# Sliding-window attention of the second block: semaphore offsets for the value product and the output transpose

A Trainium2 kernel in raw Bass, reviewed for correctness before it was run.

## The reference

~~~python
import math
import jax, jax.numpy as jnp
from jax import lax
import numpy as np
D_MODEL = 1024
BATCH = 1
SEQ = 1024
DEPTH = 1
CHUNK = 64
Q_BLOCK = 128
PLE_DIM = 256
D_FF = 4 * D_MODEL
EPS = 1e-6
GLA_HEADS = 4
GLA_DK = D_MODEL // 16
GLA_DV = D_MODEL // 8
GLA_GATE_RANK = 16
GLA_TAU = 16.0
GLA_WIDTH = GLA_HEADS * GLA_DV
MLA_HEADS = 8
MLA_NOPE = 64
MLA_ROPE = 32
MLA_V = 64
MLA_QK = MLA_NOPE + MLA_ROPE
MLA_Q_RANK = 256
MLA_KV_RANK = 128
MLA_WIDTH = MLA_HEADS * MLA_V
ROPE_THETA = 10000.0
D_MIX = GLA_WIDTH + MLA_WIDTH
IN_SPLITS = (GLA_HEADS * GLA_DK, GLA_HEADS * GLA_DK, GLA_WIDTH, GLA_GATE_RANK,
             GLA_WIDTH, MLA_Q_RANK, MLA_KV_RANK, MLA_ROPE)
D_IN = (GLA_HEADS * GLA_DK * 2 + GLA_WIDTH * 2 + GLA_GATE_RANK
        + MLA_Q_RANK + MLA_KV_RANK + MLA_ROPE)
def rms_norm(x, g):
    xf = x.astype(jnp.float32)
    y = xf * lax.rsqrt(jnp.mean(xf * xf, axis=-1, keepdims=True) + EPS)
    return (y * g.astype(jnp.float32)).astype(x.dtype)
def split_cols(t, sizes):
    out, start = [], 0
    for s in sizes:
        out.append(t[..., start:start + s])
        start += s
    return out
def rope_cos_sin(positions):
    inv_freq = ROPE_THETA ** (-jnp.arange(0, MLA_ROPE, 2, dtype=jnp.float32) / MLA_ROPE)
    ang = positions.astype(jnp.float32)[..., None] * inv_freq
    return jnp.cos(ang)[:, :, None, :], jnp.sin(ang)[:, :, None, :]
def apply_rope(x, cos, sin):
    half = x.shape[-1] // 2
    x1, x2 = x[..., :half], x[..., half:]
    c, s = cos.astype(x.dtype), sin.astype(x.dtype)
    return jnp.concatenate([x1 * c - x2 * s, x2 * c + x1 * s], axis=-1)
def gla_chunked(q, k, v, log_a):
    out_dtype = v.dtype
    B, S, H, DK = q.shape
    DV = v.shape[-1]
    NC = S // CHUNK
    def to_chunks(t):
        return t.astype(jnp.float32).reshape(B, NC, CHUNK, H, -1).transpose(1, 0, 3, 2, 4)
    qc, kc, vc, gc = to_chunks(q), to_chunks(k), to_chunks(v), to_chunks(log_a)
    causal = jnp.tril(jnp.ones((CHUNK, CHUNK), dtype=bool))[:, :, None]
    def step(state, inp):
        qi, ki, vi, gi = inp
        b = jnp.cumsum(gi, axis=2)
        b_last = b[:, :, -1:, :]
        o_inter = jnp.einsum('bhtk,bhkv->bhtv', qi * jnp.exp(b), state)
        diff = b[:, :, :, None, :] - b[:, :, None, :, :]
        decay = jnp.exp(jnp.where(causal, diff, -jnp.inf))
        scores = jnp.einsum('bhtk,bhsk,bhtsk->bhts', qi, ki, decay)
        o_intra = jnp.einsum('bhts,bhsv->bhtv', scores, vi)
        k_dec = ki * jnp.exp(b_last - b)
        state = state * jnp.exp(b_last[:, :, 0, :, None]) + jnp.einsum('bhsk,bhsv->bhkv', k_dec, vi)
        return state, o_inter + o_intra
    state0 = jnp.zeros((B, H, DK, DV), dtype=jnp.float32)
    _, oc = lax.scan(step, state0, (qc, kc, vc, gc))
    return oc.transpose(1, 0, 3, 2, 4).reshape(B, S, H, DV).astype(out_dtype)
def mla_attention(q, k, v):
    S = q.shape[1]
    scale = 1.0 / math.sqrt(MLA_QK)
    outs = []
    for blk in range(S // Q_BLOCK):
        qs, qe = blk * Q_BLOCK, (blk + 1) * Q_BLOCK
        qb, kb, vb = q[:, qs:qe], k[:, :qe], v[:, :qe]
        logits = jnp.einsum('bqhd,bkhd->bhqk', qb, kb).astype(jnp.float32) * scale
        q_chunk = (jnp.arange(qs, qe) // CHUNK)[:, None]
        k_chunk = (jnp.arange(qe) // CHUNK)[None, :]
        logits = jnp.where(k_chunk <= q_chunk, logits, -jnp.inf)
        probs = jax.nn.softmax(logits, axis=-1).astype(vb.dtype)
        outs.append(jnp.einsum('bhqk,bkhd->bqhd', probs, vb))
    return jnp.concatenate(outs, axis=1)
def first_inputs(seed: int = 0) -> dict:
    key = jax.random.key(seed)
    ks = jax.random.split(key, 24)
    f32 = jnp.float32
    def w(k, shape, fan_in):
        return jax.random.normal(k, shape, f32) * (fan_in ** -0.5)
    def gain(k, shape):
        return 1.0 + 0.1 * jax.random.normal(k, shape, f32)
    x = jax.random.normal(ks[0], (BATCH, SEQ, D_MODEL), f32)
    p = jax.random.normal(ks[1], (DEPTH, BATCH, SEQ, PLE_DIM), f32)
    offset = jax.random.randint(ks[2], (BATCH,), 0, 64, dtype=jnp.int32) * CHUNK
    positions = (offset[:, None] + jnp.arange(SEQ, dtype=jnp.int32)[None, :]).astype(jnp.int32)
    return {
        "x": x,
        "p": p,
        "positions": positions,
        "attn_norm": gain(ks[3], (DEPTH, D_MODEL)),
        "w_in": w(ks[4], (DEPTH, D_MODEL, D_IN), D_MODEL),
        "gla_gate_w2": w(ks[5], (DEPTH, GLA_GATE_RANK, GLA_HEADS * GLA_DK), GLA_GATE_RANK),
        "gla_gate_b": 0.1 * jax.random.normal(ks[6], (DEPTH, GLA_HEADS * GLA_DK), f32),
        "gla_out_norm": gain(ks[7], (DEPTH, GLA_DV)),
        "mla_q_norm": gain(ks[8], (DEPTH, MLA_Q_RANK)),
        "mla_w_uq": w(ks[9], (DEPTH, MLA_Q_RANK, MLA_HEADS * MLA_QK), MLA_Q_RANK),
        "mla_kv_norm": gain(ks[10], (DEPTH, MLA_KV_RANK)),
        "mla_w_ukv": w(ks[11], (DEPTH, MLA_KV_RANK, MLA_HEADS * (MLA_NOPE + MLA_V)), MLA_KV_RANK),
        "qk_norm_q": gain(ks[12], (DEPTH, MLA_QK)),
        "qk_norm_k": gain(ks[13], (DEPTH, MLA_QK)),
        "w_out": w(ks[14], (DEPTH, D_MIX, D_MODEL), D_MIX),
        "mlp_norm": gain(ks[15], (DEPTH, D_MODEL)),
        "w_mlp_up": w(ks[16], (DEPTH, D_MODEL, D_FF), D_MODEL),
        "w_mlp_down": w(ks[17], (DEPTH, D_FF, D_MODEL), D_FF),
        "ple_norm": gain(ks[18], (DEPTH, D_MODEL)),
        "w_ple_gate": w(ks[19], (DEPTH, D_MODEL, D_MODEL), D_MODEL),
        "b_ple_gate": 0.1 * jax.random.normal(ks[20], (DEPTH, D_MODEL), f32),
        "w_ple_proj": w(ks[21], (DEPTH, PLE_DIM, D_MODEL), PLE_DIM),
    }
def first_block(x, p, positions, attn_norm, w_in, gla_gate_w2, gla_gate_b, gla_out_norm,
              mla_q_norm, mla_w_uq, mla_kv_norm, mla_w_ukv, qk_norm_q, qk_norm_k,
              w_out, mlp_norm, w_mlp_up, w_mlp_down, ple_norm, w_ple_gate, b_ple_gate,
              w_ple_proj):
    B, S, _ = x.shape
    cos, sin = rope_cos_sin(positions)
    h = x
    for i in range(DEPTH):
        n = rms_norm(h, attn_norm[i])
        z = n @ w_in[i]
        gq, gk, gv, g_low, g_r, c_q, c_kv, k_r = split_cols(z, IN_SPLITS)
        q_g = gq.reshape(B, S, GLA_HEADS, GLA_DK) * (GLA_DK ** -0.5)
        k_g = gk.reshape(B, S, GLA_HEADS, GLA_DK)
        v_g = gv.reshape(B, S, GLA_HEADS, GLA_DV)
        log_a = jax.nn.log_sigmoid((g_low @ gla_gate_w2[i] + gla_gate_b[i]).astype(jnp.float32)) / GLA_TAU
        log_a = log_a.reshape(B, S, GLA_HEADS, GLA_DK)
        o_g = gla_chunked(q_g, k_g, v_g, log_a)
        o_g = rms_norm(o_g, gla_out_norm[i]).reshape(B, S, GLA_WIDTH) * jax.nn.silu(g_r)
        q_m = (rms_norm(c_q, mla_q_norm[i]) @ mla_w_uq[i]).reshape(B, S, MLA_HEADS, MLA_QK)
        kv = (rms_norm(c_kv, mla_kv_norm[i]) @ mla_w_ukv[i]).reshape(B, S, MLA_HEADS, MLA_NOPE + MLA_V)
        k_nope, v_m = kv[..., :MLA_NOPE], kv[..., MLA_NOPE:]
        k_rope = jnp.broadcast_to(k_r[:, :, None, :], (B, S, MLA_HEADS, MLA_ROPE))
        k_m = jnp.concatenate([k_nope, k_rope], axis=-1)
        q_m = rms_norm(q_m, qk_norm_q[i])
        k_m = rms_norm(k_m, qk_norm_k[i])
        q_m = jnp.concatenate([q_m[..., :MLA_NOPE], apply_rope(q_m[..., MLA_NOPE:], cos, sin)], axis=-1)
        k_m = jnp.concatenate([k_m[..., :MLA_NOPE], apply_rope(k_m[..., MLA_NOPE:], cos, sin)], axis=-1)
        o_m = mla_attention(q_m, k_m, v_m).reshape(B, S, MLA_WIDTH)
        h = h + jnp.concatenate([o_g, o_m], axis=-1) @ w_out[i]
        m = rms_norm(h, mlp_norm[i])
        h = h + jnp.square(jax.nn.relu(m @ w_mlp_up[i])) @ w_mlp_down[i]
        gate = jax.nn.sigmoid(rms_norm(h, ple_norm[i]) @ w_ple_gate[i] + b_ple_gate[i])
        h = h + (p[i] @ w_ple_proj[i]) * gate
    return h
POOL_WINDOWS = (2, 4, 8, 16)
N_POOL_GROUPS = len(POOL_WINDOWS)
POOL_WIDTH = D_MODEL // 2
POOL_GC = POOL_WIDTH // N_POOL_GROUPS
HEAD_DIM = 64
N_Q_HEADS = (D_MODEL // 2) // HEAD_DIM
N_KV_HEADS = 2
GROUP = N_Q_HEADS // N_KV_HEADS
ATTN_WIDTH = N_Q_HEADS * HEAD_DIM
KV_WIDTH = N_KV_HEADS * HEAD_DIM
WINDOW = 128
BLOCK = 128
NEG_INF = -1e30
ROPE_THETA_2 = 500000.0
ROT_DIM = HEAD_DIM // 4
N_BRANCHES = 2
GATE_WIDTH = N_BRANCHES * D_MODEL
IN_SPLITS_2 = (POOL_WIDTH, POOL_WIDTH + ATTN_WIDTH, POOL_WIDTH + ATTN_WIDTH + KV_WIDTH,
             POOL_WIDTH + ATTN_WIDTH + 2 * KV_WIDTH)
IN_WIDTH = POOL_WIDTH + ATTN_WIDTH + 2 * KV_WIDTH + GATE_WIDTH
D_FF_2 = 4 * D_MODEL
def _rmsnorm(x, g):
    xf = x.astype(jnp.float32)
    r = lax.rsqrt(jnp.mean(xf * xf, axis=-1, keepdims=True) + EPS)
    return (xf * r * g.astype(jnp.float32)).astype(x.dtype)
def _partial_rotary(t, cos, sin):
    half = ROT_DIM // 2
    t1 = t[..., :half]
    t2 = t[..., half:ROT_DIM]
    c = cos[None, :, None, :].astype(t.dtype)
    s = sin[None, :, None, :].astype(t.dtype)
    return jnp.concatenate([t1 * c - t2 * s, t2 * c + t1 * s, t[..., ROT_DIM:]], axis=-1)
def _multiscale_pool(u, w_pool, pool_scale):
    B, S, _ = u.shape
    uf = u.astype(jnp.float32)
    cs = jnp.pad(jnp.cumsum(uf, axis=1), ((0, 0), (1, 0), (0, 0)))
    t = jnp.arange(S)
    pooled = []
    for gi, w in enumerate(POOL_WINDOWS):
        c = cs[..., gi * POOL_GC:(gi + 1) * POOL_GC]
        upper = c[:, 1:]
        lower = jnp.pad(c[:, :S + 1 - w], ((0, 0), (w - 1, 0), (0, 0)))
        count = jnp.minimum(t + 1, w).astype(jnp.float32)[None, :, None]
        pooled.append((upper - lower) / count)
    pooled = jnp.stack(pooled, axis=2)
    diff = (pooled - uf.reshape(B, S, N_POOL_GROUPS, POOL_GC)).astype(u.dtype)
    mixed = jnp.einsum('bsgc,gcd->bsgd', diff, w_pool)
    return mixed.reshape(B, S, POOL_WIDTH) * pool_scale
def _sliding_window_sink_attention(q, k, v, sinks):
    B, S = q.shape[0], q.shape[1]
    nb = S // BLOCK
    qb = q.reshape(B, nb, BLOCK, N_KV_HEADS, GROUP, HEAD_DIM)
    def with_prev(t):
        tb = t.reshape(B, nb, BLOCK, N_KV_HEADS, HEAD_DIM)
        prev = jnp.pad(tb[:, :-1], ((0, 0), (1, 0), (0, 0), (0, 0), (0, 0)))
        return jnp.concatenate([prev, tb], axis=2)
    kk = with_prev(k)
    vv = with_prev(v)
    scale = HEAD_DIM ** -0.5
    s = jnp.einsum('bnqhgd,bnkhd->bnhgqk', qb, kk).astype(jnp.float32) * scale
    qi = jnp.arange(BLOCK)[:, None]
    kj = jnp.arange(2 * BLOCK)[None, :]
    rel = qi + BLOCK - kj
    band = (rel >= 0) & (rel < WINDOW)
    has_prev = (jnp.arange(nb) > 0)[:, None, None] | (kj >= BLOCK)[None]
    valid = band[None] & has_prev
    s = jnp.where(valid[None, :, None, None], s, NEG_INF)
    sink = jnp.broadcast_to(sinks.astype(jnp.float32).reshape(1, 1, N_KV_HEADS, GROUP, 1, 1),
                            s.shape[:-1] + (1,))
    p = jax.nn.softmax(jnp.concatenate([s, sink], axis=-1), axis=-1)[..., :-1]
    o = jnp.einsum('bnhgqk,bnkhd->bnqhgd', p.astype(v.dtype), vv)
    return o.reshape(B, S, ATTN_WIDTH)
def second_inputs(seed: int = 0) -> dict:
    key = jax.random.key(seed)
    ks = jax.random.split(key, 16)
    nrm = jax.random.normal
    f32 = jnp.float32
    def gain(k):
        return 1.0 + 0.1 * nrm(k, (DEPTH, D_MODEL), f32)
    return {
        "x": nrm(ks[0], (BATCH, SEQ, D_MODEL), f32),
        "g_mix_pre": gain(ks[1]),
        "w_in": nrm(ks[2], (DEPTH, D_MODEL, IN_WIDTH), f32) * D_MODEL ** -0.5,
        "b_in": 0.02 * nrm(ks[3], (DEPTH, IN_WIDTH), f32),
        "w_pool": nrm(ks[4], (DEPTH, N_POOL_GROUPS, POOL_GC, POOL_GC), f32) * POOL_GC ** -0.5,
        "pool_scale": 1.0 + 0.1 * nrm(ks[5], (DEPTH, POOL_WIDTH), f32),
        "attn_sinks": 0.5 * nrm(ks[6], (DEPTH, N_Q_HEADS), f32),
        "w_branch_pool": nrm(ks[7], (DEPTH, POOL_WIDTH, D_MODEL), f32) * POOL_WIDTH ** -0.5,
        "w_branch_attn": nrm(ks[8], (DEPTH, ATTN_WIDTH, D_MODEL), f32) * ATTN_WIDTH ** -0.5,
        "w_out": nrm(ks[9], (DEPTH, D_MODEL, D_MODEL), f32) * D_MODEL ** -0.5,
        "g_mix_post": gain(ks[10]),
        "g_mlp_pre": gain(ks[11]),
        "w_up": nrm(ks[12], (DEPTH, D_MODEL, D_FF_2), f32) * D_MODEL ** -0.5,
        "w_down": nrm(ks[13], (DEPTH, D_FF_2, D_MODEL), f32) * D_FF_2 ** -0.5,
        "g_mlp_post": gain(ks[14]),
    }
def second_block(x, g_mix_pre, w_in, b_in, w_pool, pool_scale, attn_sinks, w_branch_pool,
              w_branch_attn, w_out, g_mix_post, g_mlp_pre, w_up, w_down, g_mlp_post):
    B, S, _ = x.shape
    pos = jnp.arange(S, dtype=jnp.float32)
    inv_freq = ROPE_THETA_2 ** (-jnp.arange(0, ROT_DIM, 2, dtype=jnp.float32) / ROT_DIM)
    ang = pos[:, None] * inv_freq[None, :]
    cos, sin = jnp.cos(ang), jnp.sin(ang)
    for l in range(DEPTH):
        h = _rmsnorm(x, g_mix_pre[l])
        proj = jnp.einsum('bsd,de->bse', h, w_in[l]) + b_in[l]
        u_pool, q, k, v, gates = jnp.split(proj, IN_SPLITS_2, axis=-1)
        y_pool = _multiscale_pool(u_pool, w_pool[l], pool_scale[l])
        q = _partial_rotary(q.reshape(B, S, N_Q_HEADS, HEAD_DIM), cos, sin)
        k = _partial_rotary(k.reshape(B, S, N_KV_HEADS, HEAD_DIM), cos, sin)
        v = v.reshape(B, S, N_KV_HEADS, HEAD_DIM)
        y_attn = _sliding_window_sink_attention(
            q.reshape(B, S, N_KV_HEADS, GROUP, HEAD_DIM), k, v, attn_sinks[l])
        g = jax.nn.sigmoid(gates.astype(jnp.float32)).astype(x.dtype)
        g_pool, g_attn = g[..., :D_MODEL], g[..., D_MODEL:]
        merged = (g_pool * jnp.einsum('bsc,cd->bsd', y_pool, w_branch_pool[l])
                  + g_attn * jnp.einsum('bsc,cd->bsd', y_attn, w_branch_attn[l]))
        mix = jnp.einsum('bsd,de->bse', merged, w_out[l])
        x = x + _rmsnorm(mix, g_mix_post[l])
        h2 = _rmsnorm(x, g_mlp_pre[l])
        ff = jnp.einsum('bsf,fd->bsd',
                        jnp.square(jax.nn.relu(jnp.einsum('bsd,df->bsf', h2, w_up[l]))), w_down[l])
        x = x + _rmsnorm(ff, g_mlp_post[l])
    return x
def setup_inputs(seed=0):
    out = dict(first_inputs(seed))
    for name, value in second_inputs(seed + 1).items():
        if name != "x":
            out[name + "_2"] = value
    return out
def reference(
    x, p, positions, attn_norm, w_in, gla_gate_w2, gla_gate_b, gla_out_norm, mla_q_norm,
    mla_w_uq, mla_kv_norm, mla_w_ukv, qk_norm_q, qk_norm_k, w_out, mlp_norm, w_mlp_up,
    w_mlp_down, ple_norm, w_ple_gate, b_ple_gate, w_ple_proj, g_mix_pre_2, w_in_2, b_in_2,
    w_pool_2, pool_scale_2, attn_sinks_2, w_branch_pool_2, w_branch_attn_2, w_out_2,
    g_mix_post_2, g_mlp_pre_2, w_up_2, w_down_2, g_mlp_post_2,
):
    x = first_block(
        x, p, positions, attn_norm, w_in, gla_gate_w2, gla_gate_b, gla_out_norm, mla_q_norm,
        mla_w_uq, mla_kv_norm, mla_w_ukv, qk_norm_q, qk_norm_k, w_out, mlp_norm, w_mlp_up,
        w_mlp_down, ple_norm, w_ple_gate, b_ple_gate, w_ple_proj,
    )
    return second_block(
        x, g_mix_pre_2, w_in_2, b_in_2, w_pool_2, pool_scale_2, attn_sinks_2, w_branch_pool_2,
        w_branch_attn_2, w_out_2, g_mix_post_2, g_mlp_pre_2, w_up_2, w_down_2, g_mlp_post_2,
    )
_drawn_inputs = setup_inputs
def setup_inputs(seed=0):
    import zlib
    import numpy as np
    out = dict(_drawn_inputs(seed))
    spreads = {}
    factors = {'gla_gate_b': 2.89,
     'mla_q_norm': 6.879,
     'mla_kv_norm': 3.632,
     'qk_norm_q': 6.492,
     'qk_norm_k': 6.408,
     'ple_norm': 14.731,
     'b_ple_gate': 14.937,
     'b_in_2': 4.556,
     'attn_sinks_2': 8.0,
     'gla_gate_w2': 3.274,
     'gla_out_norm': 3.25}
    for name, (base, spread) in spreads.items():
        noise = np.random.default_rng([zlib.crc32(name.encode()), seed]).standard_normal(out[name].shape)
        drawn = base * np.exp(spread * noise) if base else spread * noise
        out[name] = __import__('jax').numpy.asarray(drawn.astype(out[name].dtype))
    for name, factor in factors.items():
        out[name] = (out[name] * factor).astype(out[name].dtype)
    return out
~~~

## The kernel before

This version passed the check below.

Parts that the change does not touch are left out, as marked.

~~~python
import math
from contextlib import ExitStack
import concourse.bass as bass
import numpy as np
from concourse import mybir
F32 = mybir.dt.float32
F32R = mybir.dt.float32r
I32 = mybir.dt.int32
ACT = mybir.ActivationFunctionType
ALU = mybir.AluOpType
AX_X = mybir.AxisListType.X
P = 128
S = 1024
D = 1024
DT = D // P
HALF = 512
WIN = S // P
EPS = 1e-6
CHUNK = 64
GH, GDK, GDV, GRANK = 4, 64, 128, 16
NCH = S // CHUNK
MH, NOPE, ROPE, QKD = 8, 64, 32, 96
LEVELS = [32, 16, 8, 4, 2, 1]
PIECES = [(qt, c0, min((qt + 1) * P - c0, HALF)) for qt in range(WIN) for c0 in range(0, (qt + 1) * P, HALF)]
PIECES_T = [(half, kt, max(half * HALF, kt * P), (half + 1) * HALF - max(half * HALF, kt * P))
            for half in range(2) for kt in range(4 * half + 4)]
HD, NQ, NKV = 64, 8, 2
POOL_W = (2, 4, 8, 16)
NEG = -1e30
# ... lines 30 to 33 left out
C_ATTN, C_MLP, C_PLE, C_BPLE, C_MIXPRE, C_MIXPOST, C_MLPPRE, C_MLPPOST = range(0, 64, 8)
C_BIN, C_POOLS, C_GATEB, C_GOUT, C_QN, C_KVN, C_QKQ, C_QKK, C_SINK = 64, 90, 94, 96, 97, 99, 100, 101, 102
NCOL = 110
def build(nc, t):
    ctx = ExitStack()
    with ctx:
        base = (nc.sbuf_base + 31) // 32 * 32
        nc.bump_sbuf(int(207.75 * 1024) + base - nc.sbuf_base)
        def at(name, shape, kb, dt=F32):
            return nc.alloc_sbuf_tensor_at(name, shape, dt, offset=base + int(kb * 1024))
        def sem(name):
            return ctx.enter_context(nc.semaphore(name))
        XB, PB, QB_, WB, TB, RB, CB = 0, 32, 96, 160, 184, 192, 204
        X = at("X", [P, DT, S], XB)
# ... lines 48 to 51 left out
        T = at("T", [P, 2, S], TB)
        R = at("R", [P, S], RB)
# ... lines 54 to 63 left out
        Z = at("Z", [P, 16, S], QB_)
        VT = at("VT", [P, WIN, 512], XB)
        Bc, E = at("Bc", [P, 2, S], XB + 16), at("E", [P, 2, S], XB + 24)
        KE = [at("KE0", [P, 2, S], TB), at("KE1", [P, 2, S], QB_ + 32)]
        QE = [at("QE0", [P, S], QB_ + 40), at("QE1", [P, S], QB_ + 44)]
# ... lines 69 to 72 left out
        SC = at("SC", [P, 2, 2, WIN, P], PB)
        ST8 = at("ST8", [P, 2, NCH, P], PB + 16)
        KDT = at("KDT", [P, WIN, 256], PB + 32)
        QX = at("QX", [P, 2, S], PB + 40)
        SQG = at("SQG", [P, 2, S], PB + 48)
# ... lines 78 to 80 left out
        LSQ = at("LSQ", [P, 3, S], XB)
        LRT = at("LRT", [P, 2, S], XB + 16)
        QK = at("QK", [P, 2, 2, S], XB)
        SQ = at("SQ", [P, 2, S], XB + 16)
        SW = at("SW", [P, 2, S], XB + 24)
        RR = at("RR", [P, 2, S], PB)
        CT, SN = at("CT", [P, S], PB + 8), at("SN", [P, S], PB + 12)
        PT = at("PT", [P, 4, HALF], PB + 32)
        VA = at("VA", [P, 2, WIN, P], PB + 40)
# ... lines 90 to 116 left out
        ps = ctx.enter_context(nc.psum_tensor("ps", [P, 8, HALF], F32))
# ... lines 118 to 135 left out
        m = {n: sem("mla_" + n) for n in (
            "w0", "w1", "wv", "misc", "consts", "stat", "r", "lat", "angle", "sin", "job", "jev", "sq", "rr", "nrm",
            "swap", "swn", "rope", "scores", "corner", "red", "mx", "st", "exp", "pv", "inv", "ofree", "krot", "ln")}
        s = {n: sem("swa_" + n) for n in (
            "consts", "z", "pool", "ptmp", "pmm", "y", "vtr", "vtc", "zero", "swap", "rope", "swn", "blk", "qk", "sc", "mx",
            "exp", "den", "tra", "tca", "pv", "on", "otr", "otc", "spill", "sig", "mrg", "mt", "sqsum", "scaled")}
        fin, x2_spilled = sem("fin"), sem("x2_spilled")
        def bc(ap, shape):
# ... lines 144 to 151 left out
        def tile(ap, n):
            return ap[:, n, :] if isinstance(n, int) else ap[:, bass.ds(n, 1), :].rearrange("p a b -> p (a b)")
        def stream(eng, b0, n, body, n0=0, begun=0):
            with eng.Fori(begun, n // 2) as i:
# ... lines 156 to 168 left out
        def _(sp):
            def load(b, turn, n, slot):
                if not (isinstance(b, int) and b < 2):
                    sp.wait_ge(w_lo_done, b - 1)
                sp.dma_start(w_stage[:, slot, :], t["w_stream"][bass.ds(b * P, P), :]).then_inc(w_landed[slot], 16)
# ... lines 174 to 177 left out
            def head_weights(h, slot):
                if not isinstance(h, int) or h >= 2:
                    sp.wait_ge(m["job"], h * 12 - 20)
                sp.dma_start(wq_h[:, slot, :], t["w_uq"][bass.ds(h * P, P), :]).then_inc(m[f"w{slot}"], 16)
                sp.dma_start(wk_h[:, slot, :], t["w_uk"][bass.ds(h * P, P), :]).then_inc(m[f"w{slot}"], 16)
            def swap(h, slot):
                sp.wait_ge(m["nrm"], h * 2 + 2)
                if not isinstance(h, int) or h >= 1:
                    sp.wait_ge(m["rope"], h)
                sp.dma_start(SW[64:80, :, :], QK[80:96, slot, :, :]).then_inc(m["swap"], 16)
# ... lines 188 to 198 left out
            def residual(k, turn, slot):
                if not isinstance(k, int):
                    sp.wait_ge(x_back[slot], turn * 16)
                sp.dma_start(tile(X, k), t["xT"][bass.ds(k * P, P), :]).then_inc(x_back[slot], 16)
# ... lines 203 to 301 left out
        def _(act):
            link = Link(act, act_step)
            def w_high(b, turn, slot):
                act.wait_ge(w_landed[slot], turn * 16 + 16)
                if not isinstance(b, int) or b >= 2:
                    act.wait_ge(mm_done, b - 1)
                act.activation(w_hi[:, slot, :], w_stage[:, slot, :], ACT.Copy).then_inc(w_hi_done, 1)
# ... lines 309 to 314 left out
            def square(src, norm, n, waited=False):
                if not waited:
                    square_free(norm, n)
                act.activation(sqs[:, :], src, ACT.Square).then_inc(sq_done, 1)
            def one(ap, n):
                return ap[:, n:n + 1] if isinstance(n, int) else ap[:, bass.ds(n, 1)]
            def high(hi, src, cbase, n):
                settle()
                act.activation(tile(hi, n), src, ACT.Copy, scale=one(col, n + cbase)).then_inc(operand_hi, 1)
            def inverse_root(norm, users_done):
                if users_done is not None:
                    act.wait_ge(evac_done, users_done)
                act.wait_ge(stat_done, norm + 1)
# ... lines 328 to 429 left out
            def head(h, slot, more):
# ... lines 431 to 435 left out
                for u, (half, kt, q0, width) in enumerate(PIECES_T):
                    act.wait_ge(m["st"], h * 12 + (u + 2))
                    act.wait_ge(m["pv"], h * 12 + (u + 1))
                    act.activation(PT[:, u % 4, 0:width], ps[:, 2 + u % 2, 0:width], ACT.Exp, scale=1.0 / math.sqrt(QKD))\
                       .then_inc(m["exp"], 1)
            act.sem_inc(m["exp"], 2)
            act.wait_ge(g["gated"], GH)
            for j in range(10):
# ... lines 444 to 448 left out
            act.wait_ge(m["jev"], 10)
            act.sem_inc(m["jev"], 2)
            head(0, 0, True)
            with act.Fori(0, 3) as i:
# ... lines 453 to 495 left out
                    square_free(2, n)
                    high(opQ_hi, tile(X, n), C_PLE, n)
                    square(tile(X, n), 2, n, True)
                stream(act, B_MLP1 + 56, 8, body)
            mlp(B_MLP1, opP_hi, 0, down1)
            next_high(B_GATE, B_GATE // 2, 0)
            inverse_root(2, B_GATE)
            def gate_step(b, turn, n, slot, split_next=True):
                if split_next:
                    next_high(b, turn, slot)
                act.wait_ge(evac_done, b + 1)
                settle()
                act.activation(T[:, 0, :], T[:, 0, :], ACT.Sigmoid, bias=one(col, n + C_BPLE)).then_inc(gated, 1)
                act.wait_ge(x_upd, n + 1)
                square_free(3, n)
                high(opP_hi, tile(X, n), C_MIXPRE, n)
                square(tile(X, n), 3, n, True)
            normed(act, B_GATE, 8, gate_step)
            next_high(B_WIN2, B_WIN2 // 2, 0)
            inverse_root(3, B_WIN2)
            def win2_step(b, turn, n, slot, split_next=True):
                if split_next:
                    next_high(b, turn, slot)
                act.wait_ge(evac_done, b + 1)
                settle()
                act.activation(tile(Z2, n), tile(Z2, n), ACT.Identity, bias=one(col, n + C_BIN)).then_inc(s["z"], 1)
            normed(act, B_WIN2, 10, win2_step)
            act.wait_ge(s["spill"], 16)
            for gi in range(4):
                act.wait_ge(s["pmm"], gi + 1)
                act.activation(X[:, gi, :], banks(2 * (gi % 2), 2), ACT.Copy,
                               scale=col[:, C_POOLS + gi:C_POOLS + gi + 1]).then_inc(s["y"], 1)
            for w in range(2):
                act.wait_ge(s["vtr"], w + 1)
                act.activation(vpad[:, 1 + 4 * w:5 + 4 * w, :].rearrange("p a b -> p (a b)"), ps[:, 4 + w, :], ACT.Copy)\
                   .then_inc(s["vtc"], 1)
            act.wait_ge(s["rope"], 2)
            act.wait_ge(r_done, 4)
            def blocks_in(n, slot):
                if not isinstance(n, int) or n >= 2:
                    act.wait_ge(s["qk"], n - 1)
                cols = bass.ds(n * P, P)
                settle()
                act.activation(qb2[:, slot, :, :], Z2[:, 4:8, cols], ACT.Copy).then_inc(s["blk"], 1)
                act.activation(kb2[:, slot, :], kpad[:, bass.ds(n * P, 2 * P)], ACT.Copy).then_inc(s["blk"], 1)
            def weights(n):
                act.wait_ge(s["mx"], n + 1)
                if not isinstance(n, int) or n >= 1:
                    act.wait_ge(s["tra"], n * 4)
                    act.wait_ge(s["den"], n)
                for h in range(NQ):
                    act.activation(P2[:, h, :], S2[:, h, :], ACT.Exp, bias=nm8[:, h:h + 1], accum_out=d8[:, h:h + 1])\
                       .then_inc(s["exp"], 1)
                act.activation(e8, m8, ACT.Exp).then_inc(s["exp"], 1)
            def attend(n, slot, more, blocks):
                for q in range(4):
                    act.wait_ge(s["tra"], n * 4 + (q + 1))
                    if q == 0 and (not isinstance(n, int) or n >= 1):
                        act.wait_ge(s["pv"], n)
                    act.activation(PT2[:, 2 * q:2 * q + 2, :, :].rearrange("p a b c -> p (a b c)"), ps[:, 4 + q % 2, :],
                                   ACT.Copy).then_inc(s["tca"], 1)
                if more:
                    weights(n + 1)
                if blocks:
                    blocks_in(n + 2, slot)
                act.wait_ge(s["otr"], n + 1)
                settle()
                act.activation(X[:, 4:8, bass.ds(n * P, P)], ps[:, 6, :].rearrange("p (a b) -> p a b", a=4), ACT.Copy)\
                   .then_inc(s["otc"], 1)
            act.sem_inc(s["otc"], 1)
            blocks_in(0, 0)
            blocks_in(1, 1)
            weights(0)
            with act.Fori(0, 3) as i:
                attend(i * 2, 0, True, True)
                attend(i * 2 + 1, 1, True, True)
            attend(6, 0, True, False)
            attend(7, 1, False, False)
            def split_y(k):
                if k == 0:
                    act.wait_ge(s["y"], 4)
                if k == 4:
                    act.wait_ge(s["otc"], 9)
                act.activation(opQ_hi[:, k, :], X[:, k, :], ACT.Copy).then_inc(operand_hi, 1)
            def merged(i, first):
                for j in range(2):
                    for q in range(3):
                        o = 3 * j + q
                        next_high(i * 6 + (B_MRG + o), i * 3 + (B_MRG + o) // 2, o % 2)
                        if first and o < 2:
                            for k in range(4 * o, 4 * o + 4):
                                split_y(k)
                        if q < 2:
                            act.wait_ge(evac_done, i * 6 + (B_MRG + o + 1))
                            settle()
                            act.activation(T[:, q, :], T[:, q, :], ACT.Sigmoid,
                                           bias=one(col, i * 2 + (C_BIN + 10 + 8 * q + j))).then_inc(s["sig"], 1)
            merged(0, True)
            with act.Fori(1, 4) as i:
                merged(i, False)
            for k in range(DT):
                act.wait_ge(s["mrg"], k + 2)
                if k == 0:
                    act.wait_ge(mm_done, B_WO2)
                act.activation(opQ_hi[:, k, :], X[:, k, :], ACT.Copy).then_inc(operand_hi, 1)
            def wo2_step(b, turn, n, slot):
                next_high(b, turn, slot)
                act.wait_ge(evac_done, b + 1)
                square(tile(X, n), 4, n)
            act.wait_ge(operand_ready, O_UP2)
            stream(act, B_WO2, 8, wo2_step)
            next_high(B_MLP2, B_MLP2 // 2, 0)
            inverse_root(4, B_MLP2)
            for k in range(DT):
                act.wait_ge(s["mt"], k + 1)
                high(opP_hi, X[:, k, :], C_MLPPRE, k)
                if k >= 2:
                    act.wait_ge(s["sqsum"], k - 1)
                act.activation((sqs if k % 2 == 0 else ssq)[:, :], X[:, k, :], ACT.Square).then_inc(sq_done, 1)
            act.wait_ge(s["scaled"], DT)
            inverse_root(5, B_MLP2)
            def down2():
                def body(b, turn, n, slot):
# ... lines 619 to 628 left out
        def _(v):
# ... lines 630 to 636 left out
            def one(ap, n):
                return ap[:, n:n + 1] if isinstance(n, int) else ap[:, bass.ds(n, 1)]
            def low(hi, lo, src, count, n, cbase=None):
                v.wait_ge(operand_hi, n + (count + 1))
# ... lines 641 to 667 left out
            v.wait_ge(pp_evac, 8)
            v.sem_inc(evac_done, 2)
            next_low(B_WIN, None, 0)
            v.wait_ge(r_done, 1)
# ... lines 672 to 700 left out
            v.wait_ge(g["cum"], 3)
            v.sem_inc(g["cum"], 1)
            stream(v, B_WIN + 14, 2, win_step, 14)
            v.wait_ge(evac_done, B_WOUT)
# ... lines 705 to 810 left out
            def rotate(h, slot):
                qk = QK[rows, slot, :, :]
                v.wait_ge(m["nrm"], h * 2 + 2)
                v.wait_ge(m["swap"], h * 32 + 32)
                if isinstance(h, int) and h == 0:
                    v.wait_ge(m["sin"], 2)
                v.tensor_tensor(qk, qk, bc(CT[rows, :].unsqueeze(1), [ROPE, 2, S]), ALU.mult).then_inc(m["angle"], 1)
# ... lines 818 to 829 left out
            def output(h, n, slot, half):
                o, sums = slice(64 * slot, 64 * slot + 64), slice(64 - 64 * slot, 128 - 64 * slot)
                v.wait_ge(m["pv"], h * 12 + (8 if half == 0 else 16))
                v.wait_ge(m["ofree"], h * 2 + (2 + half))
                v.reciprocal(T[o, half, 0:HALF], ps[sums, 4 + half, :]).then_inc(m["inv"], 1)
                v.wait_ge(m["inv"], h * 2 + (1 + half))
                dst = Z[o, 8 + n, half * HALF:(half + 1) * HALF] if isinstance(n, int) else \
                    Z[o, bass.ds(n + 8, 1), half * HALF:(half + 1) * HALF].rearrange("p a b -> p (a b)")
                v.tensor_tensor(dst, ps[o, 4 + half, :], T[o, half, 0:HALF], ALU.mult).then_inc(m["ofree"], 1)
            def head(h, n, n_before, slot, first, more):
                for u in range(12):
                    maximum(h, u)
                    if u == 3:
                        v.wait_ge(m["red"], h * 12 + 6)
                        v.sem_inc(m["mx"], 1)
                    if u == 5 and not first:
                        output(h - 1, n_before, 1 - slot, 1)
                v.wait_ge(m["red"], h * 12 + 14)
# ... lines 848 to 851 left out
                if more:
                    rotate(h + 1, 1 - slot)
            v.sem_inc(m["red"], 2)
            v.sem_inc(m["ofree"], 2)
            v.wait_ge(m["lat"], 4)
            normalise(0, 0)
# ... lines 858 to 882 left out
            def mlp(b0, norm, hi, lo, count0, ready0, down, last):
# ... lines 884 to 904 left out
                normed(v, b0, 8, up(0))
                if down is not None:
                    run(0, 8, down)
                else:
# ... lines 909 to 913 left out
                run(3, 0, up(3))
                zero_squares(2 if down is not None else 6)
                last()
            def acc_down(b, turn, n, slot):
# ... lines 918 to 963 left out
                    dst = T[:, slot, :]
                    v.tensor_copy(dst[:, 0:step], src[:, 0:step]).then_inc(dve_step, 1)
                    link.n += 1
                    link(v.tensor_tensor(dst[:, step:S], src[:, step:S], src[:, 0:S - step], ALU.add))
                    src, step, slot = dst, step * 2, 1 - slot
                head = T[:, slot, 0:16]
                link(v.tensor_tensor(head, src[:, 0:16], icnt[:, gi, :], ALU.mult))
                v.tensor_tensor(u[:, 0:16], head, u[:, 0:16], ALU.subtract).then_inc(dve_step, 1)
                link.n += 1
                v.scalar_tensor_tensor(u[:, 16:S], src[:, 16:S], 1.0 / width, u[:, 16:S], ALU.mult, ALU.subtract)\
                 .then_inc(s["pool"], 1)
                v.wait_ge(s["pool"], gi + 1)
                v.wait_ge(dve_step, link.n)
            for n in range(0, 10, 2):
                if n:
                    if n == 2:
                        v.wait_ge(s["consts"], 64)
                    pooled(n // 2 - 1)
                for j in range(2):
                    win2_step(B_WIN2 + n + j, None, n + j, j, n + j > 0)
            v.wait_ge(s["swap"], 128)
            q_z = Z2[:, 4:8, :]
            v.wait_ge(s["z"], 9)
            v.tensor_tensor(Z2[:, 8, :], Z2[:, 8, :], tabC[:, :], ALU.mult).then_inc(dve_step, 1)
            link.n += 1
            link(v.tensor_tensor(q_z, q_z, bc(tabC[:, :].unsqueeze(1), [P, 4, S]), ALU.mult))
            v.wait_ge(s["swn"], 1)
            v.tensor_tensor(q_z, q_z, swq[:, :, :], ALU.add).then_inc(s["rope"], 1)
            v.wait_ge(s["swn"], 2)
            v.tensor_tensor(kpad[:, P:P + S], Z2[:, 8, :], swk[:, :], ALU.add).then_inc(s["rope"], 1)
            v.wait_ge(s["rope"], 2)
            v.wait_ge(s["consts"], 80)
            sink = col[:, C_SINK:C_SINK + NQ]
            def shift(n, first):
                v.wait_ge(s["qk"], n + 1)
                if not isinstance(n, int) or n >= 1:
                    v.wait_ge(s["exp"], n * 9)
                mk = mask2[:, 0 if first else 1, :]
                v.scalar_tensor_tensor(S2[:, :, :], banks(0, 4).rearrange("p (h k) -> p h k", k=256), HD ** -0.5,
                                       bc(mk.unsqueeze(1), [P, NQ, 256]), ALU.mult, ALU.add).then_inc(s["sc"], 1)
                v.wait_ge(s["sc"], n * 5 + 1)
                v.tensor_reduce(m8, S2[:, :, :], AX_X, ALU.max).then_inc(s["sc"], 1)
                v.wait_ge(s["sc"], n * 5 + 2)
                v.tensor_tensor(m8, m8, sink, ALU.max).then_inc(s["sc"], 1)
                v.wait_ge(s["sc"], n * 5 + 3)
                v.tensor_scalar(nm8, m8, -1.0, None, ALU.mult).then_inc(s["sc"], 1)
                v.wait_ge(s["sc"], n * 5 + 4)
                v.tensor_tensor(m8, sink, m8, ALU.subtract).then_inc(s["mx"], 1)
            def reciprocals(n):
                v.wait_ge(s["exp"], n * 9 + 9)
                if not isinstance(n, int) or n >= 1:
                    v.wait_ge(s["on"], n)
                v.tensor_tensor(r8, d8, e8, ALU.add).then_inc(s["sc"], 1)
                v.wait_ge(s["sc"], n * 5 + 5)
                v.reciprocal(r8, r8).then_inc(s["den"], 1)
            def output2(n):
                v.wait_ge(s["den"], n + 1)
                v.wait_ge(s["pv"], n + 1)
                if not isinstance(n, int) or n >= 1:
                    v.wait_ge(s["otr"], n)
                v.tensor_tensor(O2[:, :].rearrange("p (h d) -> p h d", d=HD), ps[:, 7, :].rearrange("p (h d) -> p h d", d=HD),
                                bc(r8.unsqueeze(2), [P, NQ, HD]), ALU.mult).then_inc(s["on"], 1)
            shift(0, True)
            reciprocals(0)
            with v.Fori(0, 7) as i:
                shift(i + 1, False)
                output2(i)
                reciprocals(i + 1)
            output2(7)
            v.sem_inc(s["mrg"], 1)
            def merged(i, first):
                for j in range(2):
                    n = i * 2 + j
                    for q in range(2):
                        o = 3 * j + q
                        b = i * 6 + (B_MRG + o)
                        next_low(b, None, o % 2)
                        if first and o < 2:
                            for k in range(4 * o, 4 * o + 4):
                                low(opQ_hi, opQ_lo, X[:, k, :], O_Y, k)
                        v.wait_ge(mm_done, b + 1)
                        v.wait_ge(s["mrg"], n + 1)
                        v.tensor_tensor(T[:, q, :], banks(2 * (o % 2), 2), R[:, :], ALU.mult).then_inc(evac_done, 1)
                    o = 3 * j + 2
                    b = i * 6 + (B_MRG + o)
                    next_low(b, None, o % 2)
                    v.wait_ge(mm_done, b + 1)
                    v.wait_ge(s["sig"], n * 2 + 2)
                    v.tensor_tensor(T[:, 0, :], T[:, 0, :], banks(4, 2), ALU.mult).then_inc(s["ptmp"], 1)
                    v.tensor_tensor(T[:, 1, :], T[:, 1, :], banks(6, 2), ALU.mult).then_inc(s["ptmp"], 1)
                    v.wait_ge(s["ptmp"], n * 2 + 2)
                    v.sem_inc(evac_done, 1)
                    v.tensor_tensor(tile(X, n), T[:, 0, :], T[:, 1, :], ALU.add).then_inc(s["mrg"], 1)
            merged(0, True)
            with v.Fori(1, 4) as i:
                merged(i, False)
            v.wait_ge(s["mrg"], DT + 1)
            for k in range(DT):
                low(opQ_hi, opQ_lo, X[:, k, :], O_WO2, k)
            zero_squares(4)
            def wo2_step(b, turn, n, slot):
                next_low(b, turn, slot)
                v.wait_ge(mm_done, b + 1)
                v.tensor_copy(tile(X, n), banks(2 * slot, 2)).then_inc(evac_done, 1)
                add_square(4, n)
            stream(v, B_WO2, 8, wo2_step)
            next_low(B_MLP2, None, 0)
            v.wait_ge(r_done, 5)
            v.wait_ge(evac_done, B_MLP2)
            v.wait_ge(ssq_done, 45)
            v.sem_inc(ssq_done, 9)
            def scaled(k):
                v.scalar_tensor_tensor(X[:, k, :], X[:, k, :], col[:, C_MIXPOST + k:C_MIXPOST + k + 1], R[:, :],
                                       ALU.mult, ALU.mult).then_inc(s["scaled"], 1)
            scaled(0)
            scaled(1)
            for k in range(DT):
# ... lines 1081 to 1101 left out
        def _(pe):
            def product(psum, wslot, wcols, hi, lo, ks, ready=None, by_tile=False, begin=True, end=True):
                for x, k in enumerate(ks):
                    if ready is not None:
                        pe.wait_ge(operand_ready, ready(k))
                    wh = w_hi[:, wslot, wcols(k if by_tile else x)]
                    wl = w_lo[:, wslot, wcols(k if by_tile else x)]
                    for weight, operand in ((wh, hi), (wh, lo), (wl, hi)):
                        for half in range(2):
                            mm = pe.matmul(ps[:, psum + half, :], weight, operand[:, k, half * HALF:(half + 1) * HALF],
                                           start=(begin and x == 0 and weight is wh and operand is hi),
                                           stop=(end and x == len(ks) - 1 and weight is wl))
                return mm
            def wcols(x):
# ... lines 1116 to 1135 left out
            for b in range(2):
# ... lines 1137 to 1145 left out
                pe.wait_ge(pp_mm, 4 * b + 4)
                pe.sem_inc(mm_done, 1)
            pe.wait_ge(pp_evac, 8)
            pe.wait_ge(ones_set, 4)
# ... lines 1150 to 1249 left out
            def job(g):
                if not isinstance(g, int) or g >= 2:
                    pe.wait_ge(m["jev"], g - 1)
            def make(h, slot, j):
                bank, cols = 6 + j % 2, slice(j % 2 * HALF, (j % 2 + 1) * HALF)
                job(h * 12 + j)
                if j == 0:
                    pe.wait_ge(m[f"w{slot}"], (h - slot) * 16 + 32)
                    if not isinstance(h, int) or h >= 1:
                        pe.wait_ge(m["st"], h * 12 - 11)
                        pe.wait_ge(m["pv"], h * 12 - 8)
                if j < 2:
                    for k in range(2):
# ... lines 1263 to 1290 left out
            def scores_t(h, slot, more, u):
# ... lines 1292 to 1296 left out
                mm = pe.matmul(ps[:, 2 + u % 2, 0:width], QK[0:QKD + 1, slot, 1, kt * P:(kt + 1) * P],
                               QK[0:QKD + 1, slot, 0, q0:q0 + width], start=True, stop=not diagonal)
                if diagonal:
                    mm = pe.matmul(ps[:, 2 + u % 2, 0:64], mrow[0:1, :], ones[0:1, 0:64], start=False, stop=True)
                mm.then_inc(m["st"], 1)
            def values(h, slot, u):
# ... lines 1303 to 1307 left out
                pe.matmul(ps[:, 4 + half, c0:c0 + width], VA[:, slot, kt, :], PT[:, u % 4, 0:width],
                          start=(kt == 0), stop=(kt == 4 * half + 3)).then_inc(m["pv"], 1)
            def head(h, slot, more):
                if isinstance(h, int) and h == 0:
                    pe.wait_ge(m["consts"], 5)
                for u in range(12):
                    scores_of(h, slot, u)
                    if more and u < 10:
                        make(h + 1, 1 - slot, u)
                for r in range(2):
# ... lines 1318 to 1320 left out
                for u in range(12):
                    if u + 2 < 12:
                        scores_t(h, slot, more, u + 2)
                    values(h, slot, u)
            pe.sem_inc(m["st"], 1)
            pe.sem_inc(m["pv"], 4)
            for j in range(10):
                make(0, 0, j)
            pe.wait_ge(m["job"], 10)
            pe.sem_inc(m["job"], 2)
            head(0, 0, True)
            with pe.Fori(0, 3) as i:
# ... lines 1333 to 1351 left out
            behind(2, B_GATE, 8, dense(opQ_hi, opQ_lo, lambda k: O_GATE + k + 1))
            behind(3, B_WIN2, 10, dense(opP_hi, opP_lo, lambda k: O_WIN2 + k + 1))
            pe.wait_ge(evac_done, B_MRG)
            for gi in range(4):
                pe.wait_ge(s["pool"], gi + 1)
                if gi >= 2:
                    pe.wait_ge(s["y"], gi - 1)
                for half in range(2):
                    mm = pe.matmul(ps[:, 2 * (gi % 2) + half, :], wpool[:, gi, :], Z2[:, gi, half * HALF:(half + 1) * HALF],
                                   start=True, stop=True)
                mm.then_inc(s["pmm"], 1)
            pe.wait_ge(s["z"], 10)
            for w in range(2):
                for x in range(4):
                    mm = pe.transpose(ps[:, 4 + w, x * P:(x + 1) * P], Z2[:, 9, (4 * w + x) * P:(4 * w + x + 1) * P], ident[:, :])
                mm.then_inc(s["vtr"], 1)
            pe.wait_ge(s["vtc"], 2)
            pe.wait_ge(s["zero"], 2)
            pe.wait_ge(s["y"], 4)
            def scores2(n, slot):
                pe.wait_ge(s["blk"], n * 2 + 2)
                if not isinstance(n, int) or n >= 1:
                    pe.wait_ge(s["sc"], n * 5 - 4)
                for par in range(2):
                    for i in range(4):
                        h = 4 * par + i
                        mm = pe.matmul(banks(0, 4)[:, h * 256:(h + 1) * 256], qb2[64 * par:64 * par + 64, slot, i, :],
                                       kb2[64 * par:64 * par + 64, slot, :], start=True, stop=True)
                mm.then_inc(s["qk"], 1)
            def outputs_t(n):
                pe.wait_ge(s["on"], n + 1)
                pe.wait_ge(s["otc"], n + 1)
                for f in range(4):
                    mm = pe.transpose(ps[:, 6, f * P:(f + 1) * P], O2[:, f * P:(f + 1) * P], ident[:, :])
                mm.then_inc(s["otr"], 1)
            def attend(n, slot, first, more):
                if more:
                    scores2(n + 1, 1 - slot)
                if not first:
                    outputs_t(n - 1)
                pe.wait_ge(s["exp"], n * 9 + 9)
                for q in range(4):
                    if not first or q >= 2:
                        pe.wait_ge(s["tca"], n * 4 + (q - 1))
                    for x in range(4):
                        mm = pe.transpose(ps[:, 4 + q % 2, x * P:(x + 1) * P], P2[:, 2 * q + x // 2, x % 2 * P:(x % 2 + 1) * P],
                                          ident[:, :])
                    mm.then_inc(s["tra"], 1)
                pe.wait_ge(s["tca"], n * 4 + 4)
                if not first:
                    pe.wait_ge(s["on"], n)
                for h in range(NQ):
                    for kt in range(2):
                        mm = pe.matmul(ps[:, 7, h * HD:(h + 1) * HD], PT2[:, h, kt, :],
                                       vpad[:, bass.ds(n + kt, 1), (h // 4) * HD:(h // 4 + 1) * HD].rearrange("p a b -> p (a b)"),
                                       start=(kt == 0), stop=(kt == 1))
                mm.then_inc(s["pv"], 1)
            scores2(0, 0)
            attend(0, 0, True, True)
            with pe.Fori(0, 3) as i:
                attend(i * 2 + 1, 1, False, True)
                attend(i * 2 + 2, 0, False, True)
            attend(7, 1, False, False)
            outputs_t(7)
            pe.wait_ge(s["sc"], 40)
            with pe.Fori(0, 4) as i:
                for j in range(2):
                    for q in range(2):
                        o = 3 * j + q
                        b = i * 6 + (B_MRG + o)
                        dense(opP_hi, opP_lo, None)(b, None, None, o % 2)
                    o = 3 * j + 2
                    b = i * 6 + (B_MRG + o)
                    pe.wait_ge(w_lo_done, b + 1)
                    pe.wait_ge(s["mrg"], i * 2 + (j + 1))
                    product(4, o % 2, wcols, opQ_hi, opQ_lo, range(4), lambda k: O_Y + k + 1)
                    product(6, o % 2, lambda x: wcols(x + 4), opQ_hi, opQ_lo, range(4, 8), lambda k: O_Y + k + 1)\
                        .then_inc(mm_done, 1)
            stream(pe, B_WO2, 8, dense(opQ_hi, opQ_lo, lambda k: O_WO2 + k + 1))
            statistic(4)
            def first_up(up):
                pe.wait_ge(w_lo_done, B_MLP2 + 1)
                pe.wait_ge(evac_done, B_MLP2)
                pe.wait_ge(r_done, 5)
                for k in range(DT):
                    pe.wait_ge(sq_done, 8 * 5 + k + 1)
                    for half in range(2):
                        mm = pe.matmul(ps[:, 4 + half, :], ones[:, :],
                                       (sqs if k % 2 == 0 else ssq)[:, half * HALF:(half + 1) * HALF],
                                       start=(k == 0), stop=(k == DT - 1))
                    mm.then_inc(s["sqsum"], 1)
                    mm = product(0, 0, wcols, opP_hi, opP_lo, (k,), lambda k: O_UP2 + k + 1, True, k == 0, k == DT - 1)
                pe.wait_ge(s["sqsum"], DT)
                pe.sem_inc(stat_done, 1)
                mm.then_inc(mm_done, 1)
                up(B_MLP2 + 1, None, None, 1)
                stream(pe, B_MLP2, 8, up, 0, 1)
            mlp(B_MLP2, 5, opP_hi, opP_lo, O_UP2, opQ_hi, opQ_lo, O_H2, first_up)
            statistic(6)
def _layout(i):
    c = np.ascontiguousarray
    f = {k: np.asarray(v) for k, v in i.items()}
    def blocks(w):
        k, n = w.shape
        return w.reshape(k // P, P, n // P, P).transpose(2, 1, 0, 3).reshape(n // P * P, k // P * P)
    w_in = f["w_in"][0]
    q, k, v, low, r, cq, ckv, kr = np.split(w_in, np.cumsum([256, 256, 512, 16, 512, 256, 128]), axis=1)
    z = np.zeros((D, 48), np.float32)
    misc = np.concatenate([low, z, kr, z[:, :32]], axis=1)
    wp = f["w_ple_proj"][0]
    pp = [wp[:, b * 512:(b + 1) * 512].reshape(2, P, 4, P).transpose(1, 2, 0, 3).reshape(P, 1024) for b in range(2)]
    w_out = f["w_out"][0]
    w_out = np.concatenate([w_out[512:], w_out[:512]], axis=0)
    def mlp(up, down):
        u, out = blocks(up), []
# ... lines 1467 to 1522 left out
def kernel(**inputs):
# ... lines 1524 to 1527 left out
    t = {n: nc.dram_tensor("in_" + n, a.shape, mybir.dt.from_np(a.dtype), kind="ExternalInput").ap()
         for n, a in arrays.items()}
    t["out"] = nc.dram_tensor("out_T", (D, S), F32, kind="ExternalOutput").ap()
    for n in ("pp_spill", "x_spill"):
        t[n] = nc.dram_tensor(n, (D, S), F32, kind="Internal").ap()
# ... lines 1533 to 1536 left out
~~~

## The change

The attention loop of the second block passes `PT2`, `O2` and PSUM banks 6 and 7 between the tensor, scalar and vector engines under the counters `s["pv"]` and `s["otr"]`. The change has the tensor engine add one to each counter before the first block, as though a block before block 0 had already released its buffers. Every wait on the two counters in the loop moves up by one, so the "buffer is free" waits need no special case for the first block. The data path, instruction order and buffers stay as they were.

~~~diff
--- before.py
+++ after.py
@@ -549,17 +549,17 @@
                 act.activation(e8, m8, ACT.Exp).then_inc(s["exp"], 1)
             def attend(n, slot, more, blocks):
                 for q in range(4):
                     act.wait_ge(s["tra"], n * 4 + (q + 1))
-                    if q == 0 and (not isinstance(n, int) or n >= 1):
-                        act.wait_ge(s["pv"], n)
+                    if q == 0:
+                        act.wait_ge(s["pv"], n + 1)
                     act.activation(PT2[:, 2 * q:2 * q + 2, :, :].rearrange("p a b c -> p (a b c)"), ps[:, 4 + q % 2, :],
                                    ACT.Copy).then_inc(s["tca"], 1)
                 if more:
                     weights(n + 1)
                 if blocks:
                     blocks_in(n + 2, slot)
-                act.wait_ge(s["otr"], n + 1)
+                act.wait_ge(s["otr"], n + 2)
                 settle()
                 act.activation(X[:, 4:8, bass.ds(n * P, P)], ps[:, 6, :].rearrange("p (a b) -> p a b", a=4), ACT.Copy)\
                    .then_inc(s["otc"], 1)
             act.sem_inc(s["otc"], 1)
@@ -1017,11 +1017,10 @@
                 v.wait_ge(s["sc"], n * 5 + 5)
                 v.reciprocal(r8, r8).then_inc(s["den"], 1)
             def output2(n):
                 v.wait_ge(s["den"], n + 1)
-                v.wait_ge(s["pv"], n + 1)
-                if not isinstance(n, int) or n >= 1:
-                    v.wait_ge(s["otr"], n)
+                v.wait_ge(s["pv"], n + 2)
+                v.wait_ge(s["otr"], n + 1)
                 v.tensor_tensor(O2[:, :].rearrange("p (h d) -> p h d", d=HD), ps[:, 7, :].rearrange("p (h d) -> p h d", d=HD),
                                 bc(r8.unsqueeze(2), [P, NQ, HD]), ALU.mult).then_inc(s["on"], 1)
             shift(0, True)
             reciprocals(0)
@@ -1405,8 +1404,10 @@
                         mm = pe.matmul(ps[:, 7, h * HD:(h + 1) * HD], PT2[:, h, kt, :],
                                        vpad[:, bass.ds(n + kt, 1), (h // 4) * HD:(h // 4 + 1) * HD].rearrange("p a b -> p (a b)"),
                                        start=(kt == 0), stop=(kt == 1))
                 mm.then_inc(s["pv"], 1)
+            pe.sem_inc(s["pv"], 1)
+            pe.sem_inc(s["otr"], 1)
             scores2(0, 0)
             attend(0, 0, True, True)
             with pe.Fori(0, 3) as i:
                 attend(i * 2 + 1, 1, False, True)
~~~

## The check

The check is the build for the chip, then a run in the instruction-level simulator with its race detector on. The run must end, and the outputs must be finite and agree with the reference within bounds. The ways it can end:

A. it passes
B. a data race: two accesses to the same memory (SBUF, PSUM or DRAM) that nothing orders, a PSUM bank conflict among them
C. a semaphore race: a wait that different increments can meet, or an increment or clear that is not ordered with a wait and can change what the wait sees
D. deadlock or hang: instructions wait on each other for ever, whether the build finds the cycle, the simulator stops, or the run times out
E. NaN or inf turns up in an output or on the way
F. wrong values: finite, but they differ from the reference by more than the check allows
G. a read of memory that was never written or still holds another tile's data, or an access out of bounds
H. the build refuses the kernel: no space, an operand or instruction that the hardware rules do not allow, or a check of the builder such as low-precision accumulation
I. the chip stops the program with an error

## The review, before the run

The change only moves counters, so the work is to recount `pv` and `otr`, then look for any wait that should have moved and did not.

**`s["pv"]`.** `pe.sem_inc(s["pv"], 1)` gives 1. Each PE `attend(k)` adds one on its last value matmul, so block k leaves k+2 and the total is 9.
- ScalarE needs block n−1 to have finished reading `PT2` before it overwrites it. That value is (n−1)+2 = n+1, and the code says `act.wait_ge(s["pv"], n + 1)`. Trip 0 is met by the primer.
- VectorE needs block n's product in bank 7. That value is n+2, and the code says `v.wait_ge(s["pv"], n + 2)`. Block 7 needs 9, which is reached.

**`s["otr"]`.** It starts at 1, and `outputs_t(k)` leaves k+2. The calls cover blocks 0 to 6 inside `attend` and block 7 at the end, for a total of 9.
- VectorE may overwrite `O2` once `outputs_t(n-1)` has finished. That value is n+1, as written.
- ScalarE reads bank 6 after `outputs_t(n)`. That value is n+2, as written, and block 7 needs 9.

**Dropped conditions.** `output2` is called with the loop variable and with 7. ScalarE's `attend` is called with loop expressions and with 6 and 7. The old guards were therefore always true, and removing them loses no case. Block 0's threshold changes from a trivial 0 to a primed 1.

**Can a later increment meet a wait early?**
- ScalarE's `pv >= n+1`: the next increment belongs to block n. It sits behind PE's `pe.wait_ge(s["tca"], n * 4 + 4)`, so it follows this ScalarE wait.
- VectorE's `pv >= n+2`: block n+1's product waits for `pe.wait_ge(s["on"], n)` with n one higher, so `output2(n)` comes first.
- VectorE's `otr >= n+1`: `outputs_t(n)` waits for `on >= n+1`.
- ScalarE's `otr >= n+2`: `outputs_t(n+1)` waits for `otc >= n+2`. With `act.sem_inc(s["otc"], 1)` that means block n's copy is done.

Each threshold has one producer step.

**The primer itself.** A sequencer increment does not wait for earlier engine work. The PSUM page of the Trainium skill warns that such an increment is no completion signal. Here it claims no completion, because no earlier attention block exists. Later increments on both counters also come from PE, from matmuls and transposes placed after the primer. The kernel already does the same with `pe.sem_inc(m["pv"], 4)` and `act.sem_inc(s["otc"], 1)`. The MLA counter is `m["pv"]`, a different semaphore.

**Deadlock.** PE reaches the primers after `pe.wait_ge(s["y"], 4)`. Neither the `y`, `vtc` and `zero` waits before them nor anything they depend on in the shown code needs `pv` or `otr`. VectorE's new `otr >= 1` at block 0 comes after `pv >= 2`, which PE raises after both primers. No cycle is added.

**PSUM and reuse.** Banks 4 and 5 still alternate under `tca`. Bank 6 is held by `otr` and `otc`, and bank 7 by `pv` and `on`. The merge phase that follows uses `s["sc"]` at 40, `s["mrg"]` and `otc` at 9, and none of these moved.

**Shapes and numerics.** No operand, access pattern, dtype or start/stop flag changed.

**Least trusted place.** Part of the sync-engine section and the code before the scalar section are not shown. An absolute wait there on `s["pv"]` or `s["otr"]` would now pass one block early. Every visible consumer was moved. The two counters pass `PT2`, `O2` and banks 6 and 7 between PE, ScalarE and VectorE, so another listener is unlikely.

Chances: A 93%, B 2.5%, C 2%, D 1%, E 0.3%, F 0.5%, G 0.3%, H 0.3%, I 0.1%.

Forecast: A.

## The result

The version passed the check.

## Which parts matter

Each of these was run through the same check:

- the change without its part at lines 553 to 554 (from `if q == 0 and (not isinstance(n, int) or n >= 1):`) of the kernel before: passed the check
- the change without its part at lines 561 to 561 (from `act.wait_ge(s["otr"], n + 1)`) of the kernel before: failed with a data race ("PsumBankConflict: PSUM bank conflict (core 0): PE WRITE(ps) and the earlier Activation READ(ps) both use PSUM bank 6, partitions 0-31, and nothing orders them: the earlier instruction is Activation instruction #557 and engine PE is only synchronized with Activation instructions through #556. Two engines may not access one 2048-byte PSUM bank within the same 32-partition quadrant at the same time, reads included and whether or not their bytes overlap (here partitions 0-127 on Activation and 0-127 on PE): the bank is one single-ported RAM per partition and")
- the change without its part at lines 1021 to 1023 (from `v.wait_ge(s["pv"], n + 1)`) of the kernel before: failed with a data race ("PsumBankConflict: PSUM bank conflict (core 0): DVE READ(ps) and the earlier PE WRITE(ps) both use PSUM bank 7, partitions 0-31, and nothing orders them: the earlier instruction is PE instruction #6255 and engine DVE is only synchronized with PE instructions through #6232. Two engines may not access one 2048-byte PSUM bank within the same 32-partition quadrant at the same time, reads included and whether or not their bytes overlap (here partitions 0-127 on PE and 0-127 on DVE): the bank is one single-ported RAM per partition and the hardware does not arbi")

## Why

The change adds one to `s["pv"]` and `s["otr"]` before block 0 and raises four waits by one. It holds because every wait that orders data moved by the same amount as its counter. The left-out runs show in part which of them carry weight.

**Bank 7, vector engine.** PE's primer makes `pv` 1, and block k's value product leaves k+2. So `v.wait_ge(s["pv"], n + 2)` means block n's product has finished. The reverse direction is `pe.wait_ge(s["on"], n)` before the next product. With the vector engine's old waits kept beside the primer, n+1 is already reached after block n−1. The run without lines 1021 to 1023 then stopped on a bank 7 conflict, "DVE READ(ps) and the earlier PE WRITE(ps)".

**Bank 6, scalar engine.** `outputs_t(k)` leaves `otr` at k+2, so `act.wait_ge(s["otr"], n + 2)` means block n's transposes have finished. PE's wait `pe.wait_ge(s["otc"], n + 1)`, with `otc` primed to 1, guarantees only the copy of block n−1. With the old n+1, block n's copy could start on `outputs_t(n-1)` alone, and nothing would order it against `outputs_t(n)`. The run without line 561 failed there, with a PE write after an unordered Activation read of bank 6.

**`PT2`, scalar engine.** `act.wait_ge(s["pv"], n + 1)` looks as important, yet the run with the old lines 553 to 554 passed. Beside the primer, those lines ask only for block n−2's product from n = 2 on, and less before that.

The line above explains it. `act.wait_ge(s["tra"], n * 4 + (q + 1))` at q = 0 needs block n's first transposes, and PE issues those after block n−1's value products in `attend`. The Trainium skill, "TensorE: Matmul & The Clock Gate", says matmuls start and end in program order, so that wait already covers the last reads of `PT2`. The `otr` wait that ends the scalar engine's previous block gives the same order through semaphores: `outputs_t(n-1)` waits on `on`, which `output2(n-1)` raises after its own wait for that block's product. The `pv` wait here is a further guard.

**`O2`, vector engine.** `v.wait_ge(s["otr"], n + 1)` protects `outputs_t(n-1)`. PE's `attend(n)` calls `outputs_t(n - 1)` before its value products, so `pv >= n + 2` already implies it. No run separates the two waits: lines 1021 to 1023 were left out together, and the conflict reported is on bank 7, which the `pv` wait guards.

**Counts and start.** Eight blocks plus the primer bring each counter to 9. Block 7's waits ask for 9 on `pv` in `output2(7)` and 9 on `otr` in `attend(7, 1, False, False)`, and both are reached. The removed guards were always true, since `output2` is called with the loop variable and 7, and the scalar `attend` with loop expressions, 6 and 7.

**The primer (not run).** Without `pe.sem_inc(s["pv"], 1)`, the scalar engine in block 0 would stop at `act.wait_ge(s["pv"], n + 1)`, ahead of its first copy. PE, having issued the transposes for q = 0 and 1, would stop at q = 2 on `pe.wait_ge(s["tca"], n * 4 + (q - 1))`, which needs that copy. PE's first `pv` increment lies further on, so each would wait for the other.

**Not settled.** No run leaves out either primer, and none tests the vector engine's two waits apart. The pass of the whole version is evidence that no wait left unshifted in the lines not shown made this check fail, not that none needed the shift.

## On a chip

A simulator pass is not a chip run. The arguments that `tra` covers `PT2` and that `pv` covers `O2` rest on matmuls finishing in program order, which the Trainium skill's tensor engine page states from chip traces. A missing order on banks 6 or 7 could be a collision error with wrong data on a chip, where the two accesses overlap in time, by the PSUM page of that skill, but the pass with the race detector on showed none. No chip run of this kernel is shown.

## The review in hindsight

The forecast was right. The deciding step was working out that block k leaves k+2 on each counter, then checking each wait against it, with "That value is n+2" for both bank 7 and bank 6. The two failing runs show that, with the primers in, the old waits in those two places came too early.

One thing is left unsaid. The review's `PT2` step is correct as written, "ScalarE needs block n−1 to have finished reading `PT2` before it overwrites it", but it does not say that another wait already implies that order. The run without that part passed. The `tra` wait one line above, read against the order of transposes and products in PE's `attend`, shows that it is a second guard. The same reading makes the vector engine's `otr` wait redundant behind its `pv` wait. This affects the account of which line protects what, not the verdict.

## What to carry to other kernels

When a counter gets an extra starting increment, write the value each producer step leaves and check every wait against it; a consumer left one short here met its threshold a block early and gave a PSUM bank conflict. Ask of each wait whether another wait on the same engine, together with the order in which the producer's instructions finish, already implies it, and keep the wait where that finishing order is not known for the producer (PE matmuls finish in program order; DMAs need not): an unshifted wait of that kind passed the check here. So a pass with a wait left at its old value does not show that the value was right.
